# Regrouping of the final-norm scaling and output stores at the tail of the trunk

A Trainium2 kernel in Tile, reviewed for correctness before it was run.

## The reference

~~~python
import math
import jax, jax.numpy as jnp
from jax import lax
import numpy as np
D_MODEL = 2048
BATCH = 1
SEQ = 256
DEPTH = 1
CHUNK = 64
EPS = 1e-6
S5_GROUPS = 32
S5_GROUP_DIM = 16
S5_WIDTH = S5_GROUPS * S5_GROUP_DIM
S5_STATE = 64
S5_DT_MIN = 1e-3
S5_DT_MAX = 1e-1
HG_HEADS = 6
HG_DK = 128
HG_DV = 128
HG_KEY_WIDTH = HG_HEADS * HG_DK
HG_WIDTH = HG_HEADS * HG_DV
ML_HEADS = 4
ML_DH = 192
ML_WIDTH = ML_HEADS * ML_DH
ML_CONV = 4
MIX_WIDTH = S5_WIDTH + HG_WIDTH + ML_WIDTH
N_BRANCH = 3
FFN_DIM = 5632
FFN_CONV = 3
IN_WIDTHS = (S5_WIDTH,
             HG_KEY_WIDTH, HG_KEY_WIDTH,
             HG_WIDTH, HG_WIDTH,
             ML_WIDTH, ML_WIDTH, ML_WIDTH,
             ML_HEADS, ML_HEADS,
             N_BRANCH * D_MODEL)
IN_TOTAL = 12040
kernel_name = "hybrid_s5_hgrn2_mlstm_convffn"
def _split_points():
    pts, acc = [], 0
    for w in IN_WIDTHS[:-1]:
        acc += w
        pts.append(acc)
    return pts
def rms_norm(x, g):
    xf = x.astype(jnp.float32)
    y = xf * lax.rsqrt(jnp.mean(xf * xf, axis=-1, keepdims=True) + EPS)
    return (y * g.astype(jnp.float32)).astype(x.dtype)
def causal_dwconv(x, w, b):
    k, c = w.shape[0], x.shape[-1]
    y = lax.conv_general_dilated(x, w[:, None, :].astype(x.dtype), window_strides=(1,),
                                 padding=((k - 1, 0),), dimension_numbers=('NWC', 'WIO', 'NWC'),
                                 feature_group_count=c)
    return y + b.astype(x.dtype)
def to_chunks(t, n_heads, d):
    bsz, seq = t.shape[0], t.shape[1]
    return t.reshape(bsz, seq // CHUNK, CHUNK, n_heads, d).transpose(1, 0, 3, 2, 4)
def from_chunks(t):
    nc, bsz, h, l, d = t.shape
    return t.transpose(1, 0, 3, 2, 4).reshape(bsz, nc * l, h, d)
def s5_mixer(u, lam_re, lam_im, log_dt, b_re, b_im, c_re, c_im, d_skip, w_glu, b_glu):
    bsz, seq, _ = u.shape
    f32 = jnp.float32
    uf = u.astype(f32).reshape(bsz, seq, S5_GROUPS, S5_GROUP_DIM)
    dt = jnp.exp(log_dt.astype(f32))[:, None]
    lr, li = lam_re.astype(f32), lam_im.astype(f32)
    mag = jnp.exp(lr * dt)
    ar, ai = mag * jnp.cos(li * dt), mag * jnp.sin(li * dt)
    den = lr * lr + li * li
    cr = ((ar - 1.0) * lr + ai * li) / den
    ci = (ai * lr - (ar - 1.0) * li) / den
    br_, bi_ = b_re.astype(f32), b_im.astype(f32)
    bbr = cr[..., None] * br_ - ci[..., None] * bi_
    bbi = cr[..., None] * bi_ + ci[..., None] * br_
    xr = jnp.einsum('bsgp,gnp->bsgn', uf, bbr)
    xi = jnp.einsum('bsgp,gnp->bsgn', uf, bbi)
    ar_f = jnp.broadcast_to(ar, xr.shape)
    ai_f = jnp.broadcast_to(ai, xr.shape)
    def combine(e1, e2):
        a1r, a1i, x1r, x1i = e1
        a2r, a2i, x2r, x2i = e2
        return (a2r * a1r - a2i * a1i, a2r * a1i + a2i * a1r,
                a2r * x1r - a2i * x1i + x2r, a2r * x1i + a2i * x1r + x2i)
    _, _, sr, si = lax.associative_scan(combine, (ar_f, ai_f, xr, xi), axis=1)
    y = (jnp.einsum('bsgn,gpn->bsgp', sr, c_re.astype(f32))
         - jnp.einsum('bsgn,gpn->bsgp', si, c_im.astype(f32))
         + d_skip.astype(f32).reshape(S5_GROUPS, S5_GROUP_DIM) * uf)
    y = jax.nn.gelu(y.reshape(bsz, seq, S5_WIDTH))
    y = y * jax.nn.sigmoid(y @ w_glu.astype(f32) + b_glu.astype(f32))
    return y.astype(u.dtype)
def hgrn2_mixer(q_in, f_in, i_in, g_in, lb, norm_g):
    bsz, seq, _ = q_in.shape
    f32 = jnp.float32
    q = jax.nn.silu(q_in.astype(f32))
    lbf = lb.astype(f32)
    f = lbf + (1.0 - lbf) * jax.nn.sigmoid(f_in.astype(f32))
    logf = jnp.log(f)
    k = 1.0 - f
    v = i_in.astype(f32)
    qc, kc = to_chunks(q, HG_HEADS, HG_DK), to_chunks(k, HG_HEADS, HG_DK)
    vc, gc = to_chunks(v, HG_HEADS, HG_DV), to_chunks(logf, HG_HEADS, HG_DK)
    causal = jnp.tril(jnp.ones((CHUNK, CHUNK), dtype=bool))
    def step(state, xs):
        qb, kb, vb, gb = xs
        cum = jnp.cumsum(gb, axis=2)
        last = cum[:, :, -1:, :]
        inter = jnp.einsum('bhtk,bhkv->bhtv', qb * jnp.exp(cum), state)
        diff = cum[:, :, :, None, :] - cum[:, :, None, :, :]
        decay = jnp.exp(jnp.where(causal[:, :, None], diff, -jnp.inf))
        scores = jnp.einsum('bhtk,bhsk,bhtsk->bhts', qb, kb, decay)
        out = inter + jnp.einsum('bhts,bhsv->bhtv', scores, vb)
        new_state = (jnp.exp(last[:, :, 0, :])[..., None] * state
                     + jnp.einsum('bhsk,bhsv->bhkv', kb * jnp.exp(last - cum), vb))
        return new_state, out
    s0 = jnp.zeros((bsz, HG_HEADS, HG_DK, HG_DV), f32)
    _, o = lax.scan(step, s0, (qc, kc, vc, gc))
    o = rms_norm(from_chunks(o), norm_g.reshape(HG_HEADS, HG_DV))
    o = o.reshape(bsz, seq, HG_WIDTH) * jax.nn.silu(g_in.astype(f32))
    return o.astype(q_in.dtype)
def mlstm_mixer(cx, v_in, o_in, ig_in, fg_in, conv_w, conv_b, w_qk, b_ig, b_fg, norm_g):
    bsz, seq, _ = cx.shape
    f32 = jnp.float32
    ca = jax.nn.silu(causal_dwconv(cx, conv_w, conv_b)).reshape(bsz, seq, ML_HEADS, ML_DH)
    qk = jnp.einsum('bshd,hde->bshe', ca, w_qk.astype(ca.dtype)).astype(f32)
    q = qk[..., :ML_DH].reshape(bsz, seq, ML_WIDTH)
    k = (qk[..., ML_DH:] * (ML_DH ** -0.5)).reshape(bsz, seq, ML_WIDTH)
    v = v_in.astype(f32)
    ig = (ig_in + b_ig).astype(f32)
    lf = jax.nn.log_sigmoid((fg_in + b_fg).astype(f32))
    qc, kc, vc = to_chunks(q, ML_HEADS, ML_DH), to_chunks(k, ML_HEADS, ML_DH), to_chunks(v, ML_HEADS, ML_DH)
    nch = seq // CHUNK
    icc = ig.reshape(bsz, nch, CHUNK, ML_HEADS).transpose(1, 0, 3, 2)
    fcc = lf.reshape(bsz, nch, CHUNK, ML_HEADS).transpose(1, 0, 3, 2)
    causal = jnp.tril(jnp.ones((CHUNK, CHUNK), dtype=bool))
    def step(carry, xs):
        cmat, nvec, m = carry
        qb, kb, vb, ib, fb = xs
        bcum = jnp.cumsum(fb, axis=-1)
        dmat = jnp.where(causal, bcum[..., :, None] - bcum[..., None, :] + ib[..., None, :], -jnp.inf)
        inter_log = bcum + m[..., None]
        m_t = jnp.maximum(inter_log, jnp.max(dmat, axis=-1))
        w_inter = jnp.exp(inter_log - m_t)
        w_intra = jnp.exp(dmat - m_t[..., None]) * jnp.einsum('bhtd,bhsd->bhts', qb, kb)
        num = (w_inter[..., None] * jnp.einsum('bhtk,bhkv->bhtv', qb, cmat)
               + jnp.einsum('bhts,bhsv->bhtv', w_intra, vb))
        den = w_inter * jnp.einsum('bhtk,bhk->bht', qb, nvec) + jnp.sum(w_intra, axis=-1)
        h = num / jnp.maximum(jnp.abs(den), jnp.exp(-m_t))[..., None]
        m_new = m_t[..., -1]
        decay = jnp.exp(bcum[..., -1] + m - m_new)
        ws = jnp.exp(bcum[..., -1:] - bcum + ib - m_new[..., None])
        c_new = decay[..., None, None] * cmat + jnp.einsum('bhs,bhsk,bhsv->bhkv', ws, kb, vb)
        n_new = decay[..., None] * nvec + jnp.einsum('bhs,bhsk->bhk', ws, kb)
        return (c_new, n_new, m_new), h
    init = (jnp.zeros((bsz, ML_HEADS, ML_DH, ML_DH), f32),
            jnp.zeros((bsz, ML_HEADS, ML_DH), f32),
            jnp.zeros((bsz, ML_HEADS), f32))
    _, h = lax.scan(step, init, (qc, kc, vc, icc, fcc))
    h = rms_norm(from_chunks(h), norm_g.reshape(ML_HEADS, ML_DH))
    h = h.reshape(bsz, seq, ML_WIDTH) * jax.nn.sigmoid(o_in.astype(f32))
    return h.astype(cx.dtype)
def conv_ffn(h, w_up, conv_w, conv_b, w_down):
    up = causal_dwconv(h @ w_up, conv_w, conv_b)
    a, b = up[..., :FFN_DIM], up[..., FFN_DIM:]
    return (jax.nn.silu(a) * b) @ w_down
def setup_inputs(seed: int = 0) -> dict:
    key = jax.random.key(seed)
    ks = jax.random.split(key, 32)
    f32 = jnp.float32
    L, G, N, P = DEPTH, S5_GROUPS, S5_STATE, S5_GROUP_DIM
    def nrm(k, shape, scale):
        return scale * jax.random.normal(k, shape, f32)
    n_idx = jnp.arange(N, dtype=f32)
    return {
        'x': nrm(ks[0], (BATCH, SEQ, D_MODEL), 1.0),
        'mix_norm': 1.0 + nrm(ks[1], (L, D_MODEL), 0.02),
        'w_in': nrm(ks[2], (L, D_MODEL, IN_TOTAL), D_MODEL ** -0.5),
        's5_lam_re': -0.5 + nrm(ks[3], (L, G, N), 0.01),
        's5_lam_im': math.pi * n_idx + nrm(ks[4], (L, G, N), 0.01),
        's5_log_dt': jax.random.uniform(ks[5], (L, G), f32, math.log(S5_DT_MIN), math.log(S5_DT_MAX)),
        's5_b_re': nrm(ks[6], (L, G, N, P), (2 * P) ** -0.5),
        's5_b_im': nrm(ks[7], (L, G, N, P), (2 * P) ** -0.5),
        's5_c_re': nrm(ks[8], (L, G, P, N), N ** -0.5),
        's5_c_im': nrm(ks[9], (L, G, P, N), N ** -0.5),
        's5_d': nrm(ks[10], (L, S5_WIDTH), 1.0),
        's5_w_glu': nrm(ks[11], (L, S5_WIDTH, S5_WIDTH), S5_WIDTH ** -0.5),
        's5_b_glu': nrm(ks[12], (L, S5_WIDTH), 0.02),
        'hg_lower_bounds': nrm(ks[13], (L, HG_KEY_WIDTH), 1.0),
        'hg_norm': 1.0 + nrm(ks[14], (L, HG_WIDTH), 0.02),
        'ml_conv_w': nrm(ks[15], (L, ML_CONV, ML_WIDTH), 0.5),
        'ml_conv_b': nrm(ks[16], (L, ML_WIDTH), 0.02),
        'ml_w_qk': nrm(ks[17], (L, ML_HEADS, ML_DH, 2 * ML_DH), ML_DH ** -0.5),
        'ml_b_ig': nrm(ks[18], (L, ML_HEADS), 0.1),
        'ml_b_fg': jnp.linspace(3.0, 6.0, ML_HEADS, dtype=f32)[None, :] + nrm(ks[19], (L, ML_HEADS), 0.01),
        'ml_norm': 1.0 + nrm(ks[20], (L, ML_WIDTH), 0.02),
        'w_branch': nrm(ks[21], (L, MIX_WIDTH, D_MODEL), (MIX_WIDTH / N_BRANCH) ** -0.5),
        'w_out': nrm(ks[22], (L, D_MODEL, D_MODEL), D_MODEL ** -0.5),
        'ffn_norm': 1.0 + nrm(ks[23], (L, D_MODEL), 0.02),
        'ffn_w_up': nrm(ks[24], (L, D_MODEL, 2 * FFN_DIM), D_MODEL ** -0.5),
        'ffn_conv_w': nrm(ks[25], (L, FFN_CONV, 2 * FFN_DIM), FFN_CONV ** -0.5),
        'ffn_conv_b': nrm(ks[26], (L, 2 * FFN_DIM), 0.02),
        'ffn_w_down': nrm(ks[27], (L, FFN_DIM, D_MODEL), FFN_DIM ** -0.5),
        'final_norm': 1.0 + nrm(ks[28], (D_MODEL,), 0.02),
    }
def reference(x, mix_norm, w_in, s5_lam_re, s5_lam_im, s5_log_dt, s5_b_re, s5_b_im, s5_c_re, s5_c_im,
              s5_d, s5_w_glu, s5_b_glu, hg_lower_bounds, hg_norm, ml_conv_w, ml_conv_b, ml_w_qk,
              ml_b_ig, ml_b_fg, ml_norm, w_branch, w_out, ffn_norm, ffn_w_up, ffn_conv_w, ffn_conv_b,
              ffn_w_down, final_norm):
    lbs = jax.nn.softmax(hg_lower_bounds.astype(jnp.float32), axis=0)
    lbs = jnp.cumsum(lbs, axis=0) - lbs[0:1]
    splits = _split_points()
    r_a, r_b = S5_WIDTH, S5_WIDTH + HG_WIDTH
    for l in range(DEPTH):
        h = rms_norm(x, mix_norm[l])
        (u_a, q_b, f_b, i_b, og_b, cx_c, v_c, o_c, ig_c, fg_c, gates) = jnp.split(h @ w_in[l], splits, axis=-1)
        y_a = s5_mixer(u_a, s5_lam_re[l], s5_lam_im[l], s5_log_dt[l], s5_b_re[l], s5_b_im[l],
                       s5_c_re[l], s5_c_im[l], s5_d[l], s5_w_glu[l], s5_b_glu[l])
        y_b = hgrn2_mixer(q_b, f_b, i_b, og_b, lbs[l], hg_norm[l])
        y_c = mlstm_mixer(cx_c, v_c, o_c, ig_c, fg_c, ml_conv_w[l], ml_conv_b[l], ml_w_qk[l],
                          ml_b_ig[l], ml_b_fg[l], ml_norm[l])
        wb = w_branch[l]
        g_a, g_b, g_c = (gates[..., :D_MODEL], gates[..., D_MODEL:2 * D_MODEL], gates[..., 2 * D_MODEL:])
        merged = (jax.nn.sigmoid(g_a) * (y_a @ wb[:r_a])
                  + jax.nn.sigmoid(g_b) * (y_b @ wb[r_a:r_b])
                  + jax.nn.sigmoid(g_c) * (y_c @ wb[r_b:]))
        x = x + merged @ w_out[l]
        x = x + conv_ffn(rms_norm(x, ffn_norm[l]), ffn_w_up[l], ffn_conv_w[l], ffn_conv_b[l], ffn_w_down[l])
    return rms_norm(x, final_norm)
_first_inputs = setup_inputs
def setup_inputs(seed=0):
    import zlib
    import numpy as np
    out = dict(_first_inputs(seed))
    spreads = {}
    factors = {'mix_norm': 3.129,
     's5_lam_re': 64.0,
     's5_lam_im': 30.752,
     's5_log_dt': 32.408,
     's5_b_re': 44.208,
     's5_b_im': 44.712,
     's5_c_re': 43.576,
     's5_c_im': 43.92,
     's5_b_glu': 64.0,
     'hg_norm': 8.0,
     'ml_conv_b': 3.147,
     'ml_b_ig': 64.0,
     'ml_norm': 64.0,
     'ffn_norm': 11.756,
     'ffn_conv_b': 11.839,
     'final_norm': 7.458}
    for name, (base, spread) in spreads.items():
        noise = np.random.default_rng([zlib.crc32(name.encode()), seed]).standard_normal(out[name].shape)
        drawn = base * np.exp(spread * noise) if base else spread * noise
        out[name] = __import__('jax').numpy.asarray(drawn.astype(out[name].dtype))
    for name, factor in factors.items():
        out[name] = (out[name] * factor).astype(out[name].dtype)
    return out
_narrow_inputs = setup_inputs
def setup_inputs(seed=0):
    out = dict(_narrow_inputs(seed))
    wider = {'s5_w_glu': 3.14, 's5_b_glu': 5.24, 'hg_norm': 5.31, 'final_norm': 3.08}
    for name, times in wider.items():
        mean = out[name].mean()
        out[name] = (mean + times * (out[name] - mean)).astype(out[name].dtype)
    return out
_drawn_inputs = setup_inputs
def setup_inputs(seed=0):
    import zlib
    import numpy as np
    out = dict(_drawn_inputs(seed))
    spreads = {}
    factors = {}
    for name, (base, spread) in spreads.items():
        noise = np.random.default_rng([zlib.crc32(name.encode()), seed]).standard_normal(out[name].shape)
        drawn = base * np.exp(spread * noise) if base else spread * noise
        out[name] = __import__('jax').numpy.asarray(drawn.astype(out[name].dtype))
    for name, factor in factors.items():
        out[name] = (out[name] * factor).astype(out[name].dtype)
    return out
~~~

## The kernel before

This version passed the check below.

Parts that the change does not touch are left out, as marked.

~~~python
import math
from contextlib import ExitStack
import numpy as np
import concourse.bass as bass
import concourse.tile as tile
from concourse import mybir
from concourse._compat import with_exitstack
F32 = mybir.dt.float32
F32R = mybir.dt.float32r
I32 = mybir.dt.int32
AF = mybir.ActivationFunctionType
ALU = mybir.AluOpType
MULT, ADD, SUB, MAX, MIN = ALU.mult, ALU.add, ALU.subtract, ALU.max, ALU.min
LN_EXP = "natural_log_exp_and_others"
TABLES = {AF.Ln: 1, AF.Exp: 1, AF.Sigmoid: 2, AF.Silu: 3, AF.Gelu_apprx_tanh: 4}
P = 128
T = 256
D = 2048
KT = D // P
NT = 2
EPS = 1e-6
S5W, HW, MW = 512, 768, 768
HEADS = 6
MH, MD = 4, 192
FF = 5632
FT = FF // P
RAW = 2112
COLS = {}
def _columns():
    at = 0
    for name, n in (("mix", KT), ("lre", 16), ("lim", 16), ("ldt", 16), ("ffn", KT), ("fin", KT),
                    ("s5d", 4), ("bglu", 4), ("lb", 6), ("hgn", 6), ("cw", 24), ("cb", 6), ("mln", 6),
                    ("fw", 3 * 2 * FT), ("fb", 2 * FT), ("gb", 2)):
        COLS[name] = (at, n)
        at += n
    return at
NCOL = _columns()
class Clock:
    def __init__(self):
        self.t = {"pe": 0.0, "act": 0.0, "dve": 0.0, "pool": 0.0}
        self.table = None
    def run(self, eng, after, cost):
        self.t[eng] = max(self.t[eng], after + 0.07) + cost
        return self.t[eng]
def width(ap):
    n = 1
# ... lines 47 to 50 left out
def hybrid_trunk(ctx: ExitStack, tc: tile.TileContext, a, dbg=None, stop=None):
    nc = tc.nc
    ctx.enter_context(tc.manual_schedule())
    pool = ctx.enter_context(tc.tile_pool(name="sb", bufs=1))
    psum = ctx.enter_context(tc.tile_pool(name="ps", bufs=1, space=bass.MemoryType.PSUM))
    ck = Clock()
    POWERS_AT, SCALED_AT = 34.0, 45.0
    ready = {}
    def sb(shape, dt, tag, bufs=1, name=None):
        return pool.tile(shape, dt, tag=tag, bufs=bufs, name=name or tag)
    def page(i, shape, dt=F32, name=None):
        return pool.tile(shape, dt, tag=f"pg{i}", bufs=1, name=name or f"pg{i}")
    def scratch(shape=(P, T), dt=F32, name="tk"):
        return pool.tile(list(shape), dt, tag="tk", bufs=8, name=name)
    def small(shape, name, dt=F32, bufs=1):
        return pool.tile(list(shape), dt, tag="sm_" + name, bufs=bufs, name=name)
    def main_ps():
        return psum.tile([P, 512], F32, tag="mp", bufs=4, name="mp")
    opened = []
    def ring():
        opened.append([psum.tile([P, 512], F32, tag="xp", bufs=4, name="xp"), False])
        return opened[-1][0]
    def side(n=1):
        while not all(opened[k - 4][1] for k in range(len(opened), len(opened) + n) if k >= 4):
            yield "wait"
        got = []
# ... lines 77 to 84 left out
    def act(out, in_, func, after=0.0, **kw):
# ... lines 86 to 89 left out
        return ck.run("act", after, 0.18 + 0.00086 * width(in_) + 0.1 * len(kw) + load)
    def cost(eng, n, per):
        return (0.2 if n <= 64 else 0.15 + per * n) if eng == "dve" else 0.35 if n <= 64 else 0.3 + 2 * per * n
    def tt(out, in0, in1, op, after=0.0, eng="dve"):
        e = nc.vector if eng == "dve" else nc.gpsimd
        e.tensor_tensor(out=out, in0=in0, in1=in1, op=op)
        return ck.run(eng, after, cost(eng, width(out), 0.00104))
    def ts(out, in0, s1, op0, s2=None, op1=None, after=0.0, eng="dve"):
        e = nc.vector if eng == "dve" else nc.gpsimd
        if op1 is None:
            e.tensor_scalar(out=out, in0=in0, scalar1=s1, scalar2=None, op0=op0)
        else:
            e.tensor_scalar(out=out, in0=in0, scalar1=s1, scalar2=s2, op0=op0, op1=op1)
        return ck.run(eng, after, cost(eng, width(out), 0.0008))
    def stt(out, in0, s, in1, op0, op1, after=0.0):
        nc.vector.scalar_tensor_tensor(out=out, in0=in0, scalar=s, in1=in1, op0=op0, op1=op1)
        return ck.run("dve", after, cost("dve", width(out), 0.00104))
# ... lines 107 to 120 left out
    def f32(ap):
        return ap.bitcast(F32)
    def bc(ap, shape):
        return ap.broadcast_to(shape)
    def rsqrt_steps(v, shape, tag, bufs=1):
# ... lines 126 to 129 left out
        yield from until("dve", t)
        stt(w, r, -0.5, r, MULT, MULT)
        tt(w, w, v, MULT)
        return r, stt(r, w, 1.5, r, ADD, MULT)
    cols = sb([P, NCOL], F32, "cols")
    ident = sb([P, P], F32, "ident")
    ones = sb([P, P], F32, "ones")
    eps = sb([P, 1], F32, "eps")
    def col(name, i=0, n=1):
        at, _ = COLS[name]
        return cols[:, at + i:at + i + n]
    HX = sb([P, 2, KT, T], F32R, "HX")
    HH, HL = HX[:, 0], HX[:, 1]
    R1 = sb([P, T], F32, "R1")
    ACC = sb([P, T], F32, "ACC")
    r1c = sb([P, NT], F32, "r1c")
    def half(i, name):
        return pool.tile([P, 8, T], F32, tag=f"m8{i}", bufs=1, name=name)
# ... lines 148 to 151 left out
    def load(job, part=None):
        if "raw" not in job:
            job["raw"] = sb([P, RAW], F32, "raw", bufs=3)
        for i, (c0, n) in enumerate(job.get("pieces") or [(0, job["ncol"])]):
            if part is None or i == part:
                nc.sync.dma_start(out=job["raw"][:, c0:c0 + n], in_=job["src"][:, c0:c0 + n])
    def split(job, c0, n):
        raw = job["raw"]
# ... lines 160 to 167 left out
    def pump(upto=None):
        moved = True
        while moved:
            moved = False
            for g in list(gens):
# ... lines 173 to 184 left out
    def drain(name, key=None):
        def open_yet():
            return key not in ready if key else any(g[0] == name for g in gens)
        margin[0] = 0.0
        while open_yet():
            before = dict(ck.t)
            pump(upto=name)
            if before == ck.t and open_yet():
                late = max(ck.t.values())
                if min(ck.t.values()) < late:
                    ck.t = dict.fromkeys(ck.t, late)
                else:
                    raise RuntimeError(f"{name} waits for what never comes")
        margin[0] = MARGIN
    def until(eng, t):
        while ck.t[eng] < t + (margin[0] if eng == "pe" else 0.0):
            yield "wait"
    def wait_for(*names):
        while not all(n in ready for n in names):
            yield "wait"
        return max(ready[n] for n in names)
    LOAD, SPLIT, LEAD, MARGIN = 3, 2, 2.25, 0.6
    FIRST = (6.0, 8.5, 9.6, 10.4, 13.0, 15.5, 18.5, 21.0, 24.0, 26.5, 28.5, 31.0)
    def run_jobs():
        subs = [(j, k) for j, job in enumerate(jobs) for k in range(len(job["subs"]))]
        loaded = [2]
        parts = {}
        late = []
        def load_to(j):
            while loaded[0] <= min(j, len(jobs) - 1):
                load(jobs[loaded[0]])
                loaded[0] += 1
        def split_to(i):
            while len(parts) <= min(i, len(subs) - 1):
                j, k = subs[len(parts)]
                job = jobs[j]
# ... lines 221 to 234 left out
        split_to(SPLIT - 1)
        for i, (j, k) in enumerate(subs):
            job = jobs[j]
            if k == 0 and job["need"]:
# ... lines 239 to 241 left out
            if job.get("flush") == k:
                while late:
                    late = step_all(late)
            for e in ("act", "dve"):
# ... lines 246 to 252 left out
            first, evac = True, None
            while evac is None:
                try:
                    next(work)
# ... lines 257 to 262 left out
            late += [f() for f in evac]
        while late:
            late = step_all(late)
    def form_a(src, moving, evac, nk=KT, need=None, before=None, flush=False, early=False, wide=False):
        st = {}
        def finish():
# ... lines 269 to 271 left out
        def sub(k0, n, first, last):
# ... lines 273 to 295 left out
            return fn
        at = 0
        for c0 in range(0, nk, 16):
            m = min(16, nk - c0)
            subs = []
            for s0 in range(0, m, 8):
                n = min(8, m - s0)
                subs.append((s0 * P, n * P, sub(c0 + s0, n, c0 + s0 == 0, c0 + s0 + n == nk)))
            job = add_job(src[:, at:at + m * P], m * P, subs, need if c0 == 0 else None, before if c0 == 0 else None)
            if flush and c0 + m == nk:
                job["flush"] = len(subs) - 1
            at += m * P
    def form_b(src2, evac, n=T, need=None):
        st = {}
# ... lines 310 to 330 left out
    def first_products(w, evacs):
        st = {}
        def sub(g, ms):
            def fn(wh, wl):
                if g == 0:
                    for m in ms:
                        st[m] = main_ps()
                for j, m in enumerate(ms):
                    if j:
                        yield
                    ps = st[m][:, :T]
                    for i, (x, k) in enumerate([(x, k) for x in (0, 2, 1) for k in range(4)]):
                        c = (j * 4 + k) * P
                        mm(ps, (wl if x == 2 else wh)[:, c:c + P], HX[:, x % 2, 4 * g + k, :], g == 0 and i == 0,
# ... lines 345 to 361 left out
    def project():
        w = a["w_in"]
        n = 0
        def evac_u(m):
            def f(ps):
                yield from wait_for("r1")
                if m == 0:
                    v["u"] = page(7, [P, 4, T], name="u")
                ready[f"u{m}"] = tt(v["u"][:, m, :].rearrange("p (x t) -> p x t", x=2), pairs(ps), pairs(R1), MULT,
                                    after=ck.t["pe"] - 2.6)
            return f
        def evac_act(key, pg, m, count, func):
            def f(ps):
# ... lines 375 to 377 left out
                x = scratch(name="pr")
                tt(x, ps, R1, MULT, after=ck.t["pe"] - 2.6)
                yield
                ready[f"{key}{m}"] = act(v[key][:, m, :], x, func)
# ... lines 382 to 390 left out
        def evac_cx(m):
            def f(ps):
                yield from wait_for("r1")
                if m == 0:
                    v["cx"] = page(4, [P, 6, T + 3], name="cx")
                    nc.vector.memset(v["cx"][:, :, 0:3], 0.0)
                ready[f"cx{m}"] = tt(v["cx"][:, m, 3:], ps, R1, MULT, after=ck.t["pe"] - 2.6)
            return f
        def evac_v(c):
            def f(ps, i):
# ... lines 401 to 405 left out
                if c == 0:
                    ready[f"gif{i}"] = act(v["gif"][:, i, :], ps[:, T:T + 8], AF.Copy, scale=r1c[:, i:i + 1])
                at = c * T
                while at < (c + 1) * T:
                    h, o = divmod(at, MD)
                    m = min(MD - o, (c + 1) * T - at)
                    ready[f"v{c}{i}"] = act(v["v"][:, i, h, o:o + m], ps[:, at - c * T:at - c * T + m], AF.Copy,
                                            scale=r1c[:, i:i + 1], after=ck.t["pe"] - 2.6)
                    at += m
            return f
        first_products(w, [evac_u(m) for m in range(4)])
# ... lines 417 to 440 left out
    def s5_modulus():
        lre, lim = col("lre", 0, 16), col("lim", 0, 16)
        den, dw = t16("den"), t16("dw")
        tt(den, lre, lre, MULT)
# ... lines 445 to 451 left out
    def s5_parameters():
        lre, lim, ldt = col("lre", 0, 16), col("lim", 0, 16), col("ldt", 0, 16)
        kst = page(10, [P, 23, 16], name="s5k")
        nth = [1.0 / math.factorial(i) for i in range(10)]
# ... lines 456 to 458 left out
        values = ([nth[i] for i in (0, 2, 4, 6)] + [nth[i] for i in (1, 3, 5, 7)]
                  + [x for i in range(5) for x in ((-1) ** i * nth[2 * i], (-1) ** i * nth[2 * i + 1])]
                  + [l1, math.log(2.0) - l1, c1, c2, 2 * math.pi - c1 - c2])
        for i, x in enumerate(values):
            nc.gpsimd.memset(kst[:, i, :], x)
        even, odd = kst[:, 0:4, :], kst[:, 4:8, :]
        trig = kst[:, 8:18, :].rearrange("p (i x) g -> p i x g", x=2)
        ln2, pi2 = kst[:, 18:20, :], kst[:, 20:23, :]
        def gt(*k, **kw):
            return tt(*k, eng="pool", **kw)
        def gs(*k, **kw):
            return ts(*k, eng="pool", **kw)
        def over(x, n):
            return bc(x.unsqueeze(1), [P, n, 16])
        def less(r, x, n, parts, m):
            z = small([P, 4, 16], "s5_z")
# ... lines 475 to 529 left out
        Bl = page(6, [P, 2, 16, 32], name="s5bl")
        nc.sync.dma_start(out=Bl, in_=a["s5bl"])
        Cr0 = page(12, [P, 2, 16, 32], name="s5craw")
        nc.sync.dma_start(out=Cr0, in_=a["s5c"])
        gs(ar, a0, -1.0, ADD)
        gt(cr, ar, lre, MULT)
# ... lines 536 to 543 left out
        CB = page(13, [P, 1536], name="s5c")
        CM = page(15, [P, 1024 + P], name="s5ca")
        BA = page(11, [P, 1536], name="s5ba")
# ... lines 547 to 551 left out
    def s5():
# ... lines 553 to 555 left out
        H = T // 2
        def table(i, tm):
# ... lines 558 to 560 left out
            for j in range(7):
                n = 1 << j
                c, s = (bc(pw[:, x, j + 1, 8 * i:8 * i + 8].unsqueeze(1).unsqueeze(3), [P, 2, 8, n]) for x in (0, 1))
                old, new, z = tb[:, :, :, 0:n], tb[:, :, :, n:2 * n], tm[:, :, :, :n]
                tt(z, old, s, MULT, after=tp)
# ... lines 566 to 577 left out
        def times(out, x, s):
            sr, si = (bc(y.unsqueeze(1).unsqueeze(3), [P, 2, 16, 32]) for y in s)
            tt(z, x, si, MULT, after=SCALED_AT)
            yield
# ... lines 582 to 588 left out
        tt(Cw[:, 0], Cw[:, 0], z[:, 1], SUB)
        stt(Cw[:, 1], Cw[:, 1], -1.0, z[:, 0], MULT, SUB)
        yield
        yield from times(Ca, Cw, aa)
# ... lines 593 to 598 left out
        for q in range(4):
            for r in range(2):
                mm(ps[:, q, :], Bl[:, r, 4 * q:4 * q + 4, :].rearrange("p b n -> p (b n)"),
                   Cw[:, r, 4 * q:4 * q + 4, :].rearrange("p b n -> p (b n)"), r == 0, r == 1)
        tt(CBu, ps, bc(mask.unsqueeze(1), [P, 4, P]), MULT, after=ck.t["pe"])
        shut(bank)
        yield
        yg = v["u"]
        wg, stacked = [], {}
        def stack(q):
# ... lines 609 to 617 left out
            for r in range(2):
                t2 = act(thrice[r], bc(Ba[:, r, 4 * q:4 * q + 4, :].unsqueeze(2), [P, 4, 3, 32]), AF.Copy)
            yield from until("pe", t2)
            banks = yield from side(2)
# ... lines 622 to 668 left out
        def skip():
            bank, yps, q, t = v.pop("ypre")
            yield from until("dve", t)
            yield stt(yg[:, q, :], yg[:, q, :], col("s5d", q), yps, MULT, ADD)
            shut(bank)
        bu = yield from emit_bu(0)
        pend = None
        for q in range(4):
# ... lines 677 to 694 left out
            else:
                for j, pg in enumerate((12, 11)):
                    wg.append(page(pg, [P, 1024], name="wglu"))
                    nc.gpsimd.dma_start(out=wg[j], in_=a["w_glu"][:, j * 1024:(j + 1) * 1024])
# ... lines 699 to 702 left out
            for r in range(2):
                for b in range(4):
                    blk = 4 * q + b
                    scan(m2[:, r, b, :], bc(mag2[:, blk:blk + 1], [P, H]), m1[:, r, b, :], 0.0, MULT, ADD)
                    yield
            tt(m1, m2, bc(cs.unsqueeze(1), [P, 2, 4, H]), MULT)
            yield
            tt(m2, m2, bc(sn.unsqueeze(1), [P, 2, 4, H]), MULT)
            yield
            tt(m1[:, 0], m1[:, 0], m2[:, 1], SUB)
# ... lines 713 to 723 left out
        for m in range(4):
# ... lines 725 to 731 left out
            sg, so = scratch(name="sg"), scratch(name="so")
            t = act(sg, ps, AF.Sigmoid, bias=col("bglu", m))
            shut(bank)
            yield from until("dve", t)
# ... lines 736 to 739 left out
    def hgrn():
# ... lines 741 to 743 left out
        lb, t6 = small([P, 6], "lb"), small([P, 6], "lb1")
        tt(t6, col("lb", 0, 6), col("lb", 0, 6), SUB)
        t = act(t6, t6, AF.Exp)
        nc.vector.reciprocal(out=lb, in_=t6)
# ... lines 748 to 765 left out
        yield from until("dve", t)
        stt(pre, suf, -64.0 * math.log(2.0), pre, MULT, ADD)
        yield
        yield from wait_for(*[f"q{m}" for m in range(6)])
        q = v["q"]
        yield from wait_for("ba7")
        SC = page(10, [P, 12, P], name="sc")
        EB = [page(p, [P, 2, 6 * P], name="hge") for p in (11, 3)]
        KB = [page(p, [P, 12, P], name="kp") for p in (12, 6)]
        SXM = page(13, [P, 6 * P + 7 * 64], name="sx")
        SX = SXM[:, :6 * P].rearrange("p (h t) -> p h t", t=P)
# ... lines 777 to 782 left out
        for g in range(3):
# ... lines 784 to 788 left out
            yield
            tt(SC[:, 4 * g:4 * g + 4, :], ps, bc(ident.unsqueeze(1), [P, 4, P]), MULT, after=ck.t["pe"])
            shut(bank)
            yield
        def halves(x, B):
            return x.rearrange("p (n r b) -> p n r b", r=2, b=B)
        for lev in range(8):
            B = 1 << lev
            n = N6 // (2 * B)
            E, KP = EB[lev % 2], KB[lev % 2]
# ... lines 799 to 815 left out
            if lev < 7:
                if lev:
                    tt(sh[:, :, 0, :], sh[:, :, 0, :], bc(ph[:, :, 1, B - 1:B], [P, n, B]), ADD)
                    yield
                tt(ph[:, :, 1, :], ph[:, :, 1, :], bc(ph[:, :, 0, B - 1:B], [P, n, B]), ADD)
                yield
            yield from until("pe", tq)
            ksrc = KP if lev else k.rearrange("p h (i t) -> p (h i) t", i=2)
            if lev < 7:
                for g in range(2):
# ... lines 826 to 832 left out
                    dst = SC[:, 6 * g:6 * g + 6, :].rearrange("p u (n r b) -> p u n r b", r=2, b=B)
                    mk = bc(hmask[:, lev:lev + 1, :], [P, 6, 64])
                    nc.vector.copy_predicated(
                        out=dst[:, :, :, 1, :], mask=mk.rearrange("p u (n b) -> p u n b", b=B),
# ... lines 837 to 861 left out
        for g in range(3):
            ps = ops[g]
            for j in range(4):
                h, i = divmod(4 * g + j, 2)
                vs = slice(h * P, (h + 1) * P)
                if i == 0:
# ... lines 868 to 883 left out
        for u in range(12):
            h, i = divmod(u, 2)
            vs = slice(h * P, (h + 1) * P)
            t = stt(yt[:, i, vs], ops[u // 4][:, u % 4, :], r[:, u:u + 1], og[:, i, vs], MULT, MULT)
            if u % 2:
                yield
# ... lines 890 to 892 left out
    def to_channels(yt, gname, pgh, pgl, key):
# ... lines 894 to 896 left out
        for g in range(3):
# ... lines 898 to 905 left out
            for j in range(2):
                m = 2 * g + j
                t = act(yh[:, m, :], ps[:, j, :], AF.Copy, scale=col(gname, m))
            yield from until("dve", t)
            for j in range(2):
                m = 2 * g + j
                stt(yl[:, m, :], ps[:, j, :], col(gname, m), f32(yh[:, m, :]), MULT, SUB)
            shut(bank)
            yield
    def ml_conv():
        for m in range(6):
            yield from wait_for(f"cx{m}")
            cx = v["cx"]
            cv = scratch(name="cv")
            t = act(cv, cx[:, m, 3:], AF.Identity, scale=col("cw", 4 * m + 3), bias=col("cb", m), after=ready[f"cx{m}"])
            yield from until("dve", t)
            for j in range(3):
                t = stt(cv, cx[:, m, j:j + T], col("cw", 4 * m + j), cv, MULT, ADD)
            yield from until("act", t)
            ready[f"ca{m}"] = act(cx[:, m, 3:], cv, AF.Silu)
            yield
    def ml_gates():
# ... lines 928 to 949 left out
        yield from until("act", tp)
        act(ig, ps[0:4, 0:T], AF.Identity, bias=col("gb", 0)[0:4])
        t = act(fg, ps[0:4, T:2 * T], AF.Identity, bias=col("gb", 1)[0:4])
        shut(bank)
        yield from until("dve", t)
# ... lines 955 to 959 left out
        tt(lf, lf, fg, SUB, after=ta)
        scan(F, bc(ones[0:4, 0:1], [4, T]), lf, 0.0, MULT, ADD)
        yield
        A = ig
# ... lines 964 to 977 left out
    def ml_head(h):
# ... lines 979 to 1000 left out
        cmask = v["cmask"]
        stt(w[:, :T], ps[:, :T], ac[:, h:h + 1], cmask, ADD, MIN)
        t = stt(w[:, T:], ps[:, P:T], ac[:, 4 + h:5 + h], cmask[:, :P], ADD, MIN)
        shut(bank)
        yield from until("act", t)
# ... lines 1006 to 1039 left out
        for i in range(2):
            t = stt(v["yct"][:, i, h * MD:(h + 1) * MD], ps[:, i, 0:MD], dd[:, i:i + 1], so[:, i, h * MD:(h + 1) * MD], MULT, MULT)
        shut(bank)
        ready[f"ml{h}"] = t
# ... lines 1044 to 1047 left out
    merged = {}
    def gate_tile(src, m, key, at=None, wide=False):
        def evac(ps):
            if at is None:
                s = scratch(name="gate")
            else:
                if key == "a" and m == 4:
                    yield from wait_for("us2")
                if (m - 4 if key == "a" else m) % 6 == 0:
                    merged["page", m // 6] = page(at[m // 6], [P, 6, T], name="gates")
                s = merged["page", 0 if key == "a" else m // 6][:, m % 6, :]
            merged[key, m] = s
            if wide:
                total(s, ps)
                tt(s, s, R1, MULT)
            else:
                tt(s, ps, R1, MULT, after=ck.t["pe"] - 2.6)
            yield
            act(s, s, AF.Sigmoid)
        form_a(src, h_parts, evac, wide=wide)
    def branch_job(src, ms, nk, key, need):
        subs = []
        per = max(1, 8 // nk)
        for s0 in range(0, len(ms), per):
            group = ms[s0:s0 + per]
            def fn(wh, wl, group=group):
                yh, yl = v["y" + key + "h"], v["y" + key + "l"]
                out = []
                yield
                for j, m in enumerate(group):
                    ps = main_ps()[:, :T]
                    for k in range(nk):
# ... lines 1080 to 1107 left out
    def squares(x, m):
        sq = scratch(name="sq")
        t = act(sq, x, AF.Square)
        if m == 0:
            nc.gpsimd.tensor_copy(out=ACC, in_=sq)
            ck.run("pool", t, 0.3)
        elif m < KT - 1:
            tt(ACC, ACC, sq, ADD, eng="pool", after=t)
        return sq
    def row_stats(terms):
        bank = yield from side()
        ps = bank[:, :T]
        for i, x in enumerate(terms):
            mm(ps, ones, x, i == 0, i == len(terms) - 1)
        yield
        r, var, w = scratch(name="rs"), scratch(name="var"), scratch(name="rw")
        t = act(w, ps, AF.Ln, scale=1.0 / D, bias=eps[:, 0:1], after=ck.t["pe"])
        ts(var, ps, 1.0 / D, MULT, EPS, ADD, after=ck.t["pe"])
        shut(bank)
        t = act(r, w, AF.Exp, scale=-0.5, after=t)
        yield
        stt(w, r, -0.5, r, MULT, MULT, after=t)
        tt(w, w, var, MULT)
        stt(R1, w, 1.5, r, ADD, MULT)
    def table_for_ln():
        nc.scalar.preload_act_table_set(LN_EXP)
    def w_out_tiles():
        def before():
            v["x"] = []
            for i in range(2):
                v["x"].append(half(i, "x2"))
                nc.gpsimd.dma_start(out=v["x"][i], in_=a["x"][:, 8 * i:8 * i + 8, :])
            ready.pop("r1")
        def evac(m):
            def f(ps):
                x = v["x"][m // 8][:, m % 8, :]
                t = tt(x, x, ps[:, 0], ADD, after=ck.t["pe"] - 2.6)
                t = tt(x, x, ps[:, 1], ADD)
                yield
                act(HH[:, m, :], x, AF.Copy, scale=col("ffn", m))
                sq = squares(x, m)
                yield
                stt(HL[:, m, :], x, col("ffn", m), f32(HH[:, m, :]), MULT, SUB)
                if m == KT - 1:
                    def stats(t=ck.t["act"]):
                        yield from until("pe", t)
                        yield from row_stats([ACC, sq])
                        ready["r2"] = ck.t["dve"]
                    gens.append(("r1", stats()))
            return f
        for m in range(KT):
            form_a(a["w_out"][m], m_parts, evac(m), before=before if m == 0 else table_for_ln if m == 8 else None, flush=m == 0,
                   wide=True)
    gp = {}
    def ffn_up():
        def conv(ps, ch, keep):
            yield from wait_for("r2")
            up, y = scratch(name="up"), scratch(name="upc")
            total(up, ps)
            tt(up, up, R1, MULT)
            yield
            act(y, up, AF.Identity, scale=col("fw", 3 * ch + 2), bias=col("fb", ch))
            yield
            stt(y[:, 1:], up[:, :T - 1], col("fw", 3 * ch + 1), y[:, 1:], MULT, ADD)
            stt(y[:, 2:], up[:, :T - 2], col("fw", 3 * ch), y[:, 2:], MULT, ADD)
            yield
            keep["y"] = y
        def evac_a(j):
            def f(ps):
                k = {}
                yield from conv(ps, j, k)
                act(k["y"], k["y"], AF.Silu)
                gp["a", j] = k["y"]
            return f
        def evac_b(j):
            def f(ps):
                k = {}
                yield from conv(ps, FT + j, k)
                y = k["y"]
                if j % 3 == 0:
                    gp[j // 3] = page(j // 3, [P, 2, 3, T], F32R, name="g")
                tt(y, y, gp.pop(("a", j)), MULT)
                yield
                x = g_parts(j)
                act(x[:, 0], y, AF.Copy)
                yield
                tt(x[:, 1], y, f32(x[:, 0]), SUB)
            return f
        for j in range(FT):
            form_a(a["w_up"][2 * j], h_parts, evac_a(j), flush=j == 0, wide=True)
            form_a(a["w_up"][2 * j + 1], h_parts, evac_b(j), wide=True)
    def g_parts(k):
        return gp[k // 3][:, :, k % 3, :]
    def w_down_tiles():
        def evac(m):
            def f(ps):
                x = v["x"][m // 8][:, m % 8, :]
                if m < KT - 1:
                    tt(x, x, ps[:, 0], ADD, after=ck.t["pe"] - 2.6)
                    tt(x, x, ps[:, 1], ADD)
                else:
                    tt(x, x, ps, ADD, after=ck.t["pe"])
                if m < KT - 1:
                    yield
                sq = squares(x, m)
                if m < KT - 1:
                    yield
                    act(x, x, AF.Copy, scale=col("fin", m))
                else:
                    yield from row_stats([ACC, sq])
            return f
        for m in range(KT):
            form_a(a["w_down"][m], g_parts, evac(m), nk=FT, before=table_for_ln if m == 8 else None, flush=m == 0,
                   wide=m < KT - 1)
    def finish():
        at = 0
        for g, n in enumerate((1, 2, 2, 3, 4, 4)):
            i, o = divmod(at, 8)
            x = v["x"][i][:, o:o + n, :]
            if at + n == KT:
                tt(x[:, :n - 1, :], x[:, :n - 1, :], bc(R1.unsqueeze(1), [P, n - 1, T]), MULT, eng="pool")
                stt(x[:, n - 1, :], x[:, n - 1, :], col("fin", KT - 1), R1, MULT, MULT)
            else:
                tt(x, x, bc(R1.unsqueeze(1), [P, n, T]), MULT)
            (nc.sync, nc.scalar)[g % 2].dma_start(out=a["out"][:, at:at + n, :], in_=x)
            at += n
    def first_norm(load_to, split_to):
        xs = [half(i, "xT") for i in range(2)]
        def piece(p):
            return xs[p // 2][:, 4 * (p % 2):4 * (p % 2) + 4, :]
        nc.gpsimd.memset(ones, 1.0)
        nc.gpsimd.memset(eps, EPS)
        params = s5_parameters()
        next(params)
        nc.sync.dma_start(out=cols[:, :4 * KT], in_=a["cols"][:, :4 * KT])
        load(jobs[0], 0)
        for p in range(4):
            (nc.sync if p else nc.scalar).dma_start(out=piece(p), in_=a["x"][:, 4 * p:4 * p + 4, :])
            if p == 0:
                table_for_ln()
                for i in range(1, 4):
                    load(jobs[0], i)
            elif p == 1:
                load(jobs[1])
            else:
                load_to(p)
        for _ in range(8):
            mm(main_ps()[:, :T], ones, bc(ones[:, 0:1], [P, T]), True, True)
        next(params)
        sums = []
        def square(p):
            sq = page(p, [P, 4, T], name="sq0")
            act(sq, piece(p), AF.Square)
            tt(sq[:, 0:2], sq[:, 0:2], sq[:, 2:4], ADD)
            tt(sq[:, 0], sq[:, 0], sq[:, 1], ADD)
            sums.append(sq[:, 0])
        split_to(0)
        done = 0
        for p in range(4):
            for m in range(4 * p, 4 * p + 4):
                x = xs[m // 8][:, m % 8, :]
                if m % 4 == 0:
                    ts(HH[:, m, :], x, col("mix", m), MULT)
                else:
                    act(HH[:, m, :], x, AF.Copy, scale=col("mix", m))
                if m in (11, 15):
                    y = scratch(name="xm")
                    ts(y, x, col("mix", m), MULT, eng="pool")
                    tt(HL[:, m, :], y, f32(HH[:, m, :]), SUB, eng="pool")
                else:
                    stt(HL[:, m, :], x, col("mix", m), f32(HH[:, m, :]), MULT, SUB)
            for _ in jobs[p]["subs"]:
                split_to(done)
                done += 1
                if done == 8:
                    square(0)
            if p == 0:
                nc.scalar.dma_start(out=cols[:, 4 * KT:], in_=a["cols"][:, 4 * KT:])
                nc.scalar.dma_start(out=ident, in_=a["ident"])
        split_to(done)
        square(1)
        split_to(done + 1)
        square(2)
        square(3)
        s5_modulus()
        for _ in params:
            pass
        ck.t = {"pe": 6.0, "act": 31.0, "dve": 33.0, "pool": 45.0}
        return sums
    def first_stats(sums):
        yield from until("pe", ck.t["dve"])
        yield from row_stats(sums)
        yield from until("pe", ck.t["dve"])
        bank = yield from side()
        ps = bank[:, :T]
        for i in range(NT):
            transpose(ps[:, i * P:(i + 1) * P], R1[:, i * P:(i + 1) * P], ident)
        yield from until("act", ck.t["pe"])
        ready["r1"] = act(r1c, ps.rearrange("p (i t) -> p i t", i=NT)[:, :, 0], AF.Copy)
        shut(bank)
    def begin(name, g):
        def whole():
            yield from g()
            ready[name + "done"] = max(ck.t.values())
        gens.append((name, whole()))
    n, rest, evac_tok = project()
    def gate_pair(key, base, ms, src, nk, need):
        for m in ms:
            gate_tile(a["w_in"][base + m], m, key, wide=key != "a")
        branch_job(src, ms, nk, key, need)
    for m in range(8):
        gate_tile(a["w_in"][n + m], m, "a", (3, 3) if m >= 4 else None)
    for g in range(2):
        branch_job(a["w_ba"][g], list(range(4 * g, 4 * g + 4)), 4, "a", ["s5"] if g == 0 else None)
    for g in range(2, 4):
        gate_pair("a", n, list(range(4 * g, 4 * g + 4)), a["w_ba"][g], 4, None)
    for m in range(12):
        gate_tile(a["w_in"][n + 16 + m], m, "b", (8, 9), wide=True)
    project_tail(rest, evac_tok)
    for g in range(6):
        branch_job(a["w_bb"][g], [2 * g, 2 * g + 1], 6, "b", ["hg"] if g == 0 else None)
    for g in range(6, 8):
        gate_pair("b", n + 16, [2 * g, 2 * g + 1], a["w_bb"][g], 6, None)
    for m in range(12):
        gate_tile(a["w_in"][n + 32 + m], m, "c", (8, 9), wide=True)
    for g in range(6):
        branch_job(a["w_bc"][g], [2 * g, 2 * g + 1], 6, "c", ["ml"] if g == 0 else None)
    for g in range(6, 8):
        gate_pair("c", n + 32, [2 * g, 2 * g + 1], a["w_bc"][g], 6, None)
    w_out_tiles()
    ffn_up()
# ... lines 1339 to 1352 left out
_NAMES = ("x", "cols", "ident", "hmask", "cmask", "sel", "s5b", "s5bl", "s5c", "w_in", "w_vg", "w_glu", "w_qk",
          "w_ba", "w_bb", "w_bc", "w_out", "w_up", "w_down")
def _layouts(i):
# ... lines 1356 to 1364 left out
    o = {}
    o["x"] = np.asarray(i["x"])[0].T.reshape(KT, P, T).transpose(1, 0, 2)
    w = np.asarray(i["w_in"])[0]
    at = np.cumsum([0, S5W, HW, HW, HW, HW, MW, MW, MW, MH, MH])
    u, q, fg, iv, og, cx, mv, mo, ig, fo = (w[:, at[n]:at[n + 1]] for n in range(10))
    o["w_in"] = np.concatenate([stationary(u), stationary(fg), stationary(q), streamed(iv), stationary(cx),
                                streamed(mv[:, T:]), streamed(og), streamed(mo), stationary(w[:, at[10]:])])
    o["w_in"][:4] = o["w_in"][:4].reshape(4, P, 4, 512).transpose(2, 1, 0, 3).reshape(4, P, D)
    vg = np.concatenate([mv[:, :T], ig, fo], axis=1)
# ... lines 1374 to 1376 left out
    def branch(w, per):
        k = w.shape[0] // P
        return w.reshape(k, P, KT // per, per, P).transpose(2, 1, 3, 0, 4).reshape(KT // per, P, per * k * P)
    o["w_ba"], o["w_bb"], o["w_bc"] = branch(wb[:S5W], 4), branch(wb[S5W:S5W + HW], 2), branch(wb[S5W + HW:], 2)
    o["w_out"] = stationary(np.asarray(i["w_out"])[0])
# ... lines 1382 to 1387 left out
    for h in range(MH):
        at = 64 * (h % 2)
        wq[h].reshape(2 * P, 2 * MD)[at:at + MD] = qk[h]
    o["w_qk"] = wq.reshape(2, 4, P, 2 * MD).transpose(0, 2, 1, 3)
    b = np.zeros((3, 32, 4, 2, 4, P), f)
    c, bl = np.zeros((P, 2, 16, 32), f), np.zeros((P, 2, 16, 32), f)
    for r, (bn, cn) in enumerate((("s5_b_re", "s5_c_re"), ("s5_b_im", "s5_c_im"))):
        bw, cw = np.asarray(i[bn])[0], np.asarray(i[cn])[0]
        for g in range(32):
# ... lines 1397 to 1401 left out
    parts = {
        "mix": column(i["mix_norm"][0]), "ffn": column(i["ffn_norm"][0]), "fin": column(i["final_norm"]),
        "lre": column(i["s5_lam_re"][0]), "lim": column(i["s5_lam_im"][0]),
        "ldt": column(np.repeat(np.asarray(i["s5_log_dt"])[0], 64)),
# ... lines 1406 to 1427 left out
def kernel(**inputs):
# ... lines 1429 to 1432 left out
    aps = {n: nc.dram_tensor(n, x.shape, mybir.dt.from_np(x.dtype), kind="ExternalInput").ap() for n, x in arrays.items()}
    aps["out"] = nc.dram_tensor("out_0_dram", (P, KT, T), F32, kind="ExternalOutput").ap()
# ... lines 1435 to 1440 left out
~~~

## The change

The tail multiplies the sixteen residual tiles by the final row scale `R1` and stores them in growing groups, so that stores start early and overlap the remaining multiplies. The new grouping ends with a small group of two tiles, which leaves less work between the last multiply and the last store. Groups may now straddle the two eight-tile halves of `v["x"]`, so an inner loop cuts each group at the half boundary. The last group's broadcast multiply moves from GpSimd to the Vector engine, beside the final fused multiply.

~~~diff
--- before.py
+++ after.py
@@ -1220,18 +1220,22 @@
             form_a(a["w_down"][m], g_parts, evac(m), nk=FT, before=table_for_ln if m == 8 else None, flush=m == 0,
                    wide=m < KT - 1)
     def finish():
         at = 0
-        for g, n in enumerate((1, 2, 2, 3, 4, 4)):
+        for g, n in enumerate((1, 2, 3, 4, 4, 2)):
             i, o = divmod(at, 8)
-            x = v["x"][i][:, o:o + n, :]
-            if at + n == KT:
-                tt(x[:, :n - 1, :], x[:, :n - 1, :], bc(R1.unsqueeze(1), [P, n - 1, T]), MULT, eng="pool")
-                stt(x[:, n - 1, :], x[:, n - 1, :], col("fin", KT - 1), R1, MULT, MULT)
-            else:
-                tt(x, x, bc(R1.unsqueeze(1), [P, n, T]), MULT)
-            (nc.sync, nc.scalar)[g % 2].dma_start(out=a["out"][:, at:at + n, :], in_=x)
-            at += n
+            while n:
+                m = min(n, 8 - o)
+                x = v["x"][i][:, o:o + m, :]
+                if at + m == KT:
+                    if m > 1:
+                        tt(x[:, :m - 1, :], x[:, :m - 1, :], bc(R1.unsqueeze(1), [P, m - 1, T]), MULT)
+                    stt(x[:, m - 1, :], x[:, m - 1, :], col("fin", KT - 1), R1, MULT, MULT)
+                else:
+                    tt(x, x, bc(R1.unsqueeze(1), [P, m, T]), MULT)
+                (nc.sync, nc.scalar)[g % 2].dma_start(out=a["out"][:, at:at + m, :], in_=x)
+                at, n = at + m, n - m
+                i, o = divmod(at, 8)
     def first_norm(load_to, split_to):
         xs = [half(i, "xT") for i in range(2)]
         def piece(p):
             return xs[p // 2][:, 4 * (p % 2):4 * (p % 2) + 4, :]
~~~

## The check

The check is the build for the chip, then a run in the instruction-level simulator with its race detector on. The run must end, and the outputs must be finite and agree with the reference within bounds. The ways it can end:

A. it passes
B. a data race: two accesses to the same memory (SBUF, PSUM or DRAM) that nothing orders, a PSUM bank conflict among them
C. a semaphore race: a wait that different increments can meet, or an increment or clear that is not ordered with a wait and can change what the wait sees
D. deadlock or hang: instructions wait on each other for ever, whether the build finds the cycle, the simulator stops, or the run times out
E. NaN or inf turns up in an output or on the way
F. wrong values: finite, but they differ from the reference by more than the check allows
G. a read of memory that was never written or still holds another tile's data, or an access out of bounds
H. the build refuses the kernel: no space, an operand or instruction that the hardware rules do not allow, or a check of the builder such as low-precision accumulation
I. the chip stops the program with an error

## The review, before the run

Only `finish()` changes, so the questions are coverage of the sixteen tiles, the half boundary, the engine move and the ordering of the stores.

**Trip trace.** The groups `(1, 2, 3, 4, 4, 2)` sum to 16, which is `KT`.
- g=0: at=0, o=0, m=1, half 0 tile 0.
- g=1: at=1, m=min(2,7)=2, tiles 1–2.
- g=2: at=3, m=min(3,5)=3, tiles 3–5.
- g=3: at=6, o=6, m=min(4,2)=2, tiles 6–7. Then at=8, n=2, `i, o = divmod(at, 8)` gives (1, 0), and m=2 takes half 1 tiles 0–1.
- g=4: at=10, o=2, m=min(4,6)=4, half 1 tiles 2–5.
- g=5: at=14, o=6, m=2, half 1 tiles 6–7, and `at + m == KT` holds.

After g=5, `i` becomes 2, but n is 0 and nothing is indexed. Each tile is scaled once and stored once. The inner loop always ends, since o is at most 7 and therefore m is at least 1.

**Update order.** The DMA uses `a["out"][:, at:at + m, :]` before `at, n = at + m, n - m`, so source and destination agree. The tuple assignment uses the old n. Changing n inside the `for` is harmless, because the next trip rebinds it. All names are local to `finish`.

**Last group.** With m=2, `x[:, :m - 1, :]` is [P,1,T] and `bc(R1.unsqueeze(1), [P, 1, T])` matches it. The old group 0, with n=1, already built that broadcast. Tile 15 gets `col("fin", KT - 1)` times `R1`. Its evacuation skips the `act(x, x, AF.Copy, scale=col("fin", m))` that tiles 0–14 receive, so no tile gets the factor twice or misses it. The `m > 1` guard is unused with this grouping.

**Engine move.** The multiply previously had `eng="pool"`; it now takes the default Vector path. The operands are fp32 SBUF tiles starting at partition 0, so no operand rule is broken and no two inputs start in different quadrants. The arithmetic is the same product. One cross-engine dependency disappears.

**Ordering.**
- `R1` is written by the Vector `stt(R1, w, 1.5, r, ADD, MULT)` in `row_stats` and read by Vector here. Tile tracks that dependency, and the earlier groups already relied on it.
- The x tiles are last written by ScalarE (0–14) or by Vector (15), and `squares` reads them on ScalarE. Tile tracks these RAW and WAR pairs by region.
- Each store reads a slice whose writers are all Vector instructions emitted before it. For its data the last store now waits on Vector alone, where it used to wait on GpSimd and Vector.
- In g=5, `tt` and `stt` write disjoint columns.
- Nothing writes x after its store, so no buffer is reused in flight. The output ranges in DRAM are disjoint.

**Queues and semaphores.** There are seven stores instead of six: three on sync and four on scalar, with both g=3 pieces on scalar. Tile emits all the semaphores and the code sets none by hand. The scalar stores wait for their data on Vector work that precedes them, and that work waits on no store, so these dependencies form no cycle.

**Space and scheduling.** No tile is allocated, and no PSUM is touched. `ck.run` changes only the modelled clock at the kernel's tail, after the evacuations that use it.

**Least trusted place.** The g=3 straddle is the only new index path. A stale `i` or `o` there would read half 0 past tile 7. The recomputation `i, o = divmod(at, 8)` at the end of the inner loop closes it. The call site of `finish()` is not shown, but the function's interface is unchanged.

Chances: A 96%, B 0.7%, C 0.5%, D 0.4%, E 0.2%, F 0.9%, G 0.5%, H 0.7%, I 0.1%.

Forecast: A

## The result

The version passed the check. It also gave the right result on a Trainium2 chip.

## An earlier try

An earlier version of this change produced NaN or inf:

~~~text
NonfiniteError: dt.float32@x2_7940_set:[[2048, 128], [1, 256]]_acted has 32766 nonfinite elements, 99.993896484375%
~~~

From that version to this one:

~~~diff
--- before.py
+++ after.py
@@ -128,19 +128,19 @@
         t = act(w, v, AF.Ln)
         t = act(r, w, AF.Exp, scale=-0.5, after=t)
         yield from until("dve", t)
         stt(w, r, -0.5, r, MULT, MULT)
         tt(w, w, v, MULT)
         return r, stt(r, w, 1.5, r, ADD, MULT)
     cols = sb([P, NCOL], F32, "cols")
     ident = sb([P, P], F32, "ident")
     ones = sb([P, P], F32, "ones")
-    mean = sb([P, P], F32, "mean")
+    eps = sb([P, 1], F32, "eps")
     def col(name, i=0, n=1):
         at, _ = COLS[name]
         return cols[:, at + i:at + i + n]
     HX = sb([P, 2, KT, T], F32R, "HX")
     HH, HL = HX[:, 0], HX[:, 1]
     R1 = sb([P, T], F32, "R1")
     ACC = sb([P, T], F32, "ACC")
     r1c = sb([P, NT], F32, "r1c")
     def half(i, name):
@@ -1112,27 +1112,31 @@
             nc.gpsimd.tensor_copy(out=ACC, in_=sq)
             ck.run("pool", t, 0.3)
         elif m < KT - 1:
             tt(ACC, ACC, sq, ADD, eng="pool", after=t)
         return sq
     def row_stats(terms):
         bank = yield from side()
         ps = bank[:, :T]
         for i, x in enumerate(terms):
-            mm(ps, mean, x, i == 0, i == len(terms) - 1)
+            mm(ps, ones, x, i == 0, i == len(terms) - 1)
         yield
-        r, w = scratch(name="rs"), scratch(name="rw")
-        ts(r, ps, EPS, ADD, -0.5, MULT, after=ck.t["pe"])
+        r, var, w = scratch(name="rs"), scratch(name="var"), scratch(name="rw")
+        t = act(w, ps, AF.Ln, scale=1.0 / D, bias=eps[:, 0:1], after=ck.t["pe"])
+        ts(var, ps, 1.0 / D, MULT, EPS, ADD, after=ck.t["pe"])
+        shut(bank)
+        t = act(r, w, AF.Exp, scale=-0.5, after=t)
         yield
-        stt(w, r, -0.5, r, MULT, MULT)
-        stt(w, ps, EPS, w, ADD, MULT)
-        shut(bank)
+        stt(w, r, -0.5, r, MULT, MULT, after=t)
+        tt(w, w, var, MULT)
         stt(R1, w, 1.5, r, ADD, MULT)
+    def table_for_ln():
+        nc.scalar.preload_act_table_set(LN_EXP)
     def w_out_tiles():
         def before():
             v["x"] = []
             for i in range(2):
                 v["x"].append(half(i, "x2"))
                 nc.gpsimd.dma_start(out=v["x"][i], in_=a["x"][:, 8 * i:8 * i + 8, :])
             ready.pop("r1")
         def evac(m):
             def f(ps):
@@ -1146,19 +1150,19 @@
                 stt(HL[:, m, :], x, col("ffn", m), f32(HH[:, m, :]), MULT, SUB)
                 if m == KT - 1:
                     def stats(t=ck.t["act"]):
                         yield from until("pe", t)
                         yield from row_stats([ACC, sq])
                         ready["r2"] = ck.t["dve"]
                     gens.append(("r1", stats()))
             return f
         for m in range(KT):
-            form_a(a["w_out"][m], m_parts, evac(m), before=before if m == 0 else None, flush=m == 0,
+            form_a(a["w_out"][m], m_parts, evac(m), before=before if m == 0 else table_for_ln if m == 8 else None, flush=m == 0,
                    wide=True)
     gp = {}
     def ffn_up():
         def conv(ps, ch, keep):
             yield from wait_for("r2")
             up, y = scratch(name="up"), scratch(name="upc")
             total(up, ps)
             tt(up, up, R1, MULT)
             yield
@@ -1207,19 +1211,19 @@
                     yield
                 sq = squares(x, m)
                 if m < KT - 1:
                     yield
                     act(x, x, AF.Copy, scale=col("fin", m))
                 else:
                     yield from row_stats([ACC, sq])
             return f
         for m in range(KT):
-            form_a(a["w_down"][m], g_parts, evac(m), nk=FT, flush=m == 0,
+            form_a(a["w_down"][m], g_parts, evac(m), nk=FT, before=table_for_ln if m == 8 else None, flush=m == 0,
                    wide=m < KT - 1)
     def finish():
         at = 0
         for g, n in enumerate((1, 2, 3, 4, 4, 2)):
             i, o = divmod(at, 8)
             while n:
                 m = min(n, 8 - o)
                 x = v["x"][i][:, o:o + m, :]
                 if at + m == KT:
@@ -1230,26 +1234,27 @@
                     tt(x, x, bc(R1.unsqueeze(1), [P, m, T]), MULT)
                 (nc.sync, nc.scalar)[g % 2].dma_start(out=a["out"][:, at:at + m, :], in_=x)
                 at, n = at + m, n - m
                 i, o = divmod(at, 8)
     def first_norm(load_to, split_to):
         xs = [half(i, "xT") for i in range(2)]
         def piece(p):
             return xs[p // 2][:, 4 * (p % 2):4 * (p % 2) + 4, :]
         nc.gpsimd.memset(ones, 1.0)
-        nc.gpsimd.memset(mean, 1.0 / D)
+        nc.gpsimd.memset(eps, EPS)
         params = s5_parameters()
         next(params)
         nc.sync.dma_start(out=cols[:, :4 * KT], in_=a["cols"][:, :4 * KT])
         load(jobs[0], 0)
         for p in range(4):
             (nc.sync if p else nc.scalar).dma_start(out=piece(p), in_=a["x"][:, 4 * p:4 * p + 4, :])
             if p == 0:
+                table_for_ln()
                 for i in range(1, 4):
                     load(jobs[0], i)
             elif p == 1:
                 load(jobs[1])
             else:
                 load_to(p)
         for _ in range(8):
             mm(main_ps()[:, :T], ones, bc(ones[:, 0:1], [P, T]), True, True)
         next(params)
~~~

## Why

**Tile coverage.** The groups `(1, 2, 3, 4, 4, 2)` start at tiles 0, 1, 3, 6, 10 and 14. Only the fourth crosses tile 8. There `m = min(n, 8 - o)` cuts four tiles into two and two, and `i, o = divmod(at, 8)` at the end of the inner loop moves the second piece to half 1, offset 0. Every tile is scaled once and stored once.

The slip closest to hand is to omit that recomputation. The second piece would then still have i=0 and o=6, so m=min(2, 2)=2. Tiles 6 and 7 of half 0 would be scaled a second time and stored at output tiles 8 and 9. All addresses would be legal and written, so finite wrong values would be the likely outcome (not run).

**Store addresses.** The store uses `a["out"][:, at:at + m, :]` before `at, n = at + m, n - m`, so source and destination agree. Advancing `at` before the store would shift the output pieces, and the last would ask for tiles 16 and 17, which `a["out"]` does not have (not run).

**The last group.** `if at + m == KT` is true only for tiles 14 and 15. Tile 14 already carries `act(x, x, AF.Copy, scale=col("fin", m))` and needs only `R1`. Tile 15 skipped that step and gets `col("fin", KT - 1)` and `R1` in one `stt`. A last group of one tile would have made the broadcast slice empty; `if m > 1` guards that, though no trip needs it here.

**Engine and ordering.** `R1` is written by `stt(R1, w, 1.5, r, ADD, MULT)` on Vector, and the moved multiply now reads it on Vector too. Each store follows its multiplies in program order, and Tile derives the waits from the tile accesses. No later line of `finish` writes a stored slice. The simulator's race detector reported nothing.

**What the earlier try decides.** It holds the same `finish()`: the loop appears only as unchanged context in the second diff. What differs is `row_stats`, with its constants and table preloads. So the nonfinite values are not evidence against the regrouping.

In the earlier `row_stats`, `ts(r, ps, EPS, ADD, -0.5, MULT, after=ck.t["pe"])` gives r = -0.5·v, where v is the mean square plus `EPS`. The next lines are one Newton step for v^-0.5, which needs a positive seed already near the root. Instead R1 = (1.5 − 0.125·v³)·(−0.5·v):
- At v = 1 it is about −0.69, where 1 is correct.
- For large v it grows like v⁴/16.

An estimate from the input scales puts v at the second norm in the hundreds. At v = 600, R1 is near 8e9. The feed-forward block multiplies two branches that each carry that factor, so x could reach roughly 1e25, and `AF.Square` would then exceed the fp32 range. An almost wholly nonfinite `_acted` result for an `x2` slice fits that.

The passing version seeds with `AF.Ln` and `AF.Exp` at scale −0.5, which is v^-0.5 up to table error, and the Newton step squares that error. It also keeps `var` in SBUF, so `shut(bank)` may come before the refinement.

**Not settled.** The message does not say whether the `w_out` or the `w_down` phase produced the first nonfinite value. No run changes the seed alone. No timing is shown, so whether the regrouping shortens the tail is open.

## On a chip

The version gave the right result on a Trainium2 chip, so for that run nothing is left open about the values. Program order alone does not make a same-engine read after a write safe: the page "VectorE: DVE Perf Modes" of the Trainium skill reports stale reads between consecutive Vector instructions without a semaphore, and `R1`, written on Vector in `row_stats`, is now read on Vector throughout `finish`, so it rests on the waits that Tile emits. The chip result says nothing of speed.

## The review in hindsight

The forecast of A was right. The deciding step was the trip trace of the fourth group, "Then at=8, n=2, `i, o = divmod(at, 8)` gives (1, 0)", together with the check that tile 15 alone lacks the `fin` scale.

One sentence is wrong: "A stale `i` or `o` there would read half 0 past tile 7." With o still 6 and n=2, `m = min(n, 8 - o)` is 2, so the slice is tiles 6 and 7 again. The access would stay in bounds, and the effect would be a double scale and wrong stores at tiles 8 and 9. Putting the stale numbers into the `min` line would have shown that the hazard belongs under F and not G.

The review says little about how `R1` gets its value. It was unchanged from the passing kernel, so this did no harm here; the earlier try, which differed there and not in `finish`, ended in nonfinite values.

## What to carry to other kernels

When a loop cuts groups at a buffer boundary, write out offset, length and half for the trip that crosses, then repeat it with each update left out, to learn whether a slip would go out of bounds or silently repeat a tile. When a scale factor comes from a Newton step, evaluate the seed at v = 1 and at a large v: with a seed of −0.5·v one step gives −0.69 at v = 1, where 1 is due, and the result grows in size without bound. When an attempt that bundles two changes fails, compare it with the passing version before blaming either change.
